# A change to a kernel

A Trainium2 kernel in Tile for eight cores. Each change is traced through the code before it is run; then its result is given, and at the end why.

## The inputs

From the reference program:

~~~python
D_MODEL = 1024
BATCH = 1
SEQ = 256
DEPTH = 4
N_MIXERS = 3
MOBA_HEADS = 8
MOBA_HEAD_DIM = D_MODEL // MOBA_HEADS
MOBA_BLOCK = 256
MOBA_TOPK = 3
MOBA_Q_BLOCK = 64
SCONV_WIDTH = 3
GDN_HEADS = 8
GDN_HEAD_DIM = D_MODEL // GDN_HEADS
GDN_CONV_WIDTH = 4
GDN_CHUNK = 64
FFN_DIM = 2816
FFN_CONV_WIDTH = 3
NORM_EPS = 1e-6
NEG_INF = -1e30
N_MOBA = (DEPTH + 2) // 3
N_SCONV = (DEPTH + 1) // 3
N_GDN = DEPTH // 3
kernel_name = 'hybrid_moba_shortconv_gdn_convffn'
_drawn_inputs = setup_float32
def setup_float32(seed: int = 0) -> dict:
    key = jax.random.key(0)
    ks = jax.random.split(key, 24)
    f32 = jnp.float32
    d = D_MODEL
    def dense(k, shape):
        return jax.random.normal(k, shape, f32) * (shape[-2] ** -0.5)
    def gain(k, shape):
        return 1.0 + 0.02 * jax.random.normal(k, shape, f32)
    def conv(k, shape):
        return jax.random.normal(k, shape, f32) * (shape[-2] ** -0.5)
    dt = jnp.exp(jax.random.uniform(ks[14], (N_GDN, GDN_HEADS), f32, math.log(1e-3), math.log(1e-1)))
    return {
        'x': jax.random.normal(ks[0], (BATCH, SEQ, d), f32),
        'mix_norm': gain(ks[1], (DEPTH, d)),
        'ffn_norm': gain(ks[2], (DEPTH, d)),
        'final_norm': gain(ks[3], (d,)),
        'moba_w_qkv': dense(ks[4], (N_MOBA, d, 3 * d)),
        'moba_w_o': dense(ks[5], (N_MOBA, d, d)),
        'sconv_w_in': dense(ks[6], (N_SCONV, d, 3 * d)),
        'sconv_conv': conv(ks[7], (N_SCONV, SCONV_WIDTH, d)),
        'sconv_w_out': dense(ks[8], (N_SCONV, d, d)),
        'gdn_w_in': dense(ks[9], (N_GDN, d, 4 * d + 2 * GDN_HEADS)),
        'gdn_conv': conv(ks[10], (N_GDN, GDN_CONV_WIDTH, 3 * d)),
        'gdn_a_log': jnp.log(jax.random.uniform(ks[11], (N_GDN, GDN_HEADS), f32, 1.0, 16.0)),
        'gdn_dt_bias': dt + jnp.log(-jnp.expm1(-dt)),
        'gdn_norm': gain(ks[12], (N_GDN, GDN_HEAD_DIM)),
        'gdn_w_o': dense(ks[13], (N_GDN, d, d)),
        'ffn_w_up': dense(ks[15], (DEPTH, d, 2 * FFN_DIM)),
        'ffn_conv': conv(ks[16], (DEPTH, FFN_CONV_WIDTH, 2 * FFN_DIM)),
        'ffn_w_down': dense(ks[17], (DEPTH, FFN_DIM, d)),
    }
def setup_float32(seed=0):
    import zlib
    import numpy as np
    out = dict(_drawn_inputs(seed))
    spreads = {}
    factors = {}
    for name, (base, spread) in spreads.items():
        noise = np.random.default_rng([zlib.crc32(name.encode()), seed]).standard_normal(out[name].shape)
        drawn = base * np.exp(spread * noise) if base else spread * noise
        out[name] = jnp.asarray(drawn.astype(out[name].dtype))
    for name, factor in factors.items():
        out[name] = (out[name] * factor).astype(out[name].dtype)
    return out
def setup_inputs():
    return {k: jnp.asarray(v).astype(jnp.bfloat16) for k, v in setup_float32(0).items()}
~~~

## The kernel

This version passes the check below. Parts that the changes do not touch are left out, as marked.

~~~python
import ml_dtypes
import numpy as np
import concourse.bass as bass
from concourse import mybir
BF = mybir.dt.bfloat16
F32 = mybir.dt.float32
ALU = mybir.AluOpType
AF = mybir.ActivationFunctionType
AX = mybir.AxisListType
D = 1024
SEQ = 256
NP = 2
PT = SEQ // NP
OT = PT // 8
FF = 2816
FS = FF // 8
OFF = (0, 128, 224)
EPS = 1e-6
NEG = -1e30
GROUPS = [list(range(8))]
LC = tuple(float(c) for c in np.polynomial.chebyshev.Chebyshev.interpolate(
    lambda t: np.log1p(t) / np.maximum(t, 1e-12), 4, domain=[0, 1]).convert(kind=np.polynomial.Polynomial).coef)
BIAS = 4.0
CORES = ("core_a", "core_b", "hbm")
def input_shard_spec():
    return {
        "moba_w_o": (None, CORES, None),
        "sconv_w_out": (None, CORES, None),
        "gdn_w_o": (None, CORES, None),
        "ffn_w_down": (None, CORES, None),
    }
def _tables():
    j = np.arange(128)[:, None]
    i = np.arange(128)[None, :]
    b16 = (i // 16 == j // 16) & (i != j)
    t = [np.where(i >= j, 0.0, NEG), np.where(j >= i, 0.0, NEG), b16 * -1.0, b16 * -1.0, (i == j) * 1.0, (i == j) * 1.0]
    for b in (16, 32, 64):
        t.append(((j // b == i // b + 1) & ((i // b) % 2 == 0)) * 1.0)
    return np.stack(t, axis=1).astype(ml_dtypes.bfloat16)
class LZ:
    def __init__(self, k, root, shape, fn, key=None):
        self.k, self.root, self.shape, self.fn, self.key = k, root, tuple(shape), fn, key
    def get(self):
        return self.fn()
    def __getitem__(self, i):
        return LZ(self.k, self.root, np.broadcast_to(np.int8(0), self.shape)[i].shape, lambda: self.fn()[i], self.key)
    def on(self, key):
        return LZ(self.k, self.root, self.shape, self.fn, key)
    def unsqueeze(self, i):
        sh = list(self.shape)
        sh.insert(i, 1)
        return LZ(self.k, self.root, sh, lambda: self.fn().unsqueeze(i), self.key)
    def to_broadcast(self, sh):
        return LZ(self.k, self.root, sh, lambda: self.fn().to_broadcast(sh), self.key)
    def rearrange(self, pat, **kw):
        lhs, rhs = pat.split("->")
        def parse(t):
            out, cur = [], None
            for w in t.replace("(", " ( ").replace(")", " ) ").split():
                if w == "(":
                    cur = []
                elif w == ")":
                    out.append(cur)
                    cur = None
                elif cur is None:
                    out.append([w])
                else:
                    cur.append(w)
            return out
        size = dict(kw)
        for grp, n in zip(parse(lhs), self.shape):
            free = [w for w in grp if w not in size]
            known = 1
            for w in grp:
                known *= size.get(w, 1)
            for w in free:
                size[w] = n // known
        sh = []
        for grp in parse(rhs):
            n = 1
            for w in grp:
                n *= size[w]
            sh.append(n)
        return LZ(self.k, self.root, sh, lambda: self.fn().rearrange(pat, **kw), self.key)
class Root:
    def __init__(self, kind, tag, nbufs, dt):
        self.kind, self.tag, self.nbufs, self.dt = kind, tag, nbufs, dt
        self.ops, self.last_w, self.readers = [], {}, {}
        self.last_any = None
        self.prev = None
class Op:
    def __init__(self, eng, dur, lat, fn, name):
        self.eng, self.dur, self.lat, self.fn, self.name = eng, dur, lat, fn, name
        self.preds, self.succs = {}, []
        self.new = []
        self.xfer = 0.0
        self.roots = []
class Eng:
    def __init__(self, k, name, real):
        self._k, self._n, self._r = k, name, real
    def __getattr__(self, f):
        def call(*a, **kw):
            return self._k.rec(self._n, self._r, f, a, kw)
        return call
class K:
    def __init__(self, tc, ins, outs):
        self.tc, self.nc, self.ins, self.out = tc, tc.nc, ins, outs[0]
        nc = self.nc
        self.n = 0
        self.ops, self.loads = [], []
        self.T, self.V, self.S, self.G = (Eng(self, n, e) for n, e in
                                          (("T", nc.tensor), ("V", nc.vector), ("S", nc.scalar), ("G", nc.gpsimd)))
        self.tagseq = {}
    def mk(self, kind, pool, shape, dt, name, tag, bufs):
        self.n += 1
        nm = f"{name}_{self.n}"
        root = Root(kind, tag, bufs, dt)
        cell = []
        def get():
            if not cell:
                cell.append(getattr(self, pool).tile(list(shape), dt, name=nm, tag=tag, bufs=bufs))
            return cell[0]
        q = self.tagseq.setdefault(tag, [])
        root.prev = q[-1] if q else None
        root.idx = len(q)
        q.append(root)
        return LZ(self, root, shape, get)
    def ps(self, p=None):
        p = self.p if p is None else p
        return self.mk("ps", "psum", [128, 512], F32, "ps", f"ps{p}", 4)
    def psb(self, p=None):
        p = self.p if p is None else p
        return self.mk("ps", "psum", [128, 1024], BF, "psb", f"ps{p}", 4)
    def w(self, shape, dt, tag, bufs=1):
        return self.mk("sb", "work", shape, dt, tag, f"{tag}_{self.p}", bufs)
    def c(self, shape, dt, name, tag=None):
        return self.mk("sb", "const", shape, dt, name, tag or name, 1)
    def link(self, op, reads, writes):
        for z in reads + writes:
            r = z.root
            if op not in r.ops:
                r.ops.append(op)
                op.roots.append(r)
        def dep(o, lat):
            if o is not op:
                op.preds[o] = max(op.preds.get(o, 0.0), lat)
        for z in reads:
            r = z.root
            if z.key is None:
                for o in r.last_w.values():
                    dep(o, o.lat)
            else:
                for kk in (z.key, None):
                    if kk in r.last_w:
                        dep(r.last_w[kk], r.last_w[kk].lat)
        for z in writes:
            r = z.root
            keys = list(set(r.last_w) | set(r.readers)) if z.key is None else [z.key, None]
            for kk in keys:
                if kk in r.last_w:
                    o = r.last_w[kk]
                    dep(o, 0.0 if o.eng == op.eng else o.lat)
                for o in r.readers.get(kk, ()):
                    dep(o, 0.0 if o.eng == op.eng else 0.1)
        for z in reads + writes:
            r = z.root
            if r.kind == "ps":
                o = r.last_any
                if o is not None and o.eng != op.eng:
                    dep(o, o.lat)
        for z in reads + writes:
            if z.root.kind == "ps":
                z.root.last_any = op
        for z in reads:
            z.root.readers.setdefault(z.key, []).append(op)
        for z in writes:
            r = z.root
            if z.key is None:
                r.last_w, r.readers = {None: op}, {}
            else:
                r.last_w[z.key] = op
                r.readers[z.key] = []
    def cost(self, eng, f, out, reads, kw):
        def size(z):
            n = 1
            for v in z.shape[1:]:
                n *= v
            return n
        n = size(out)
        if eng == "T":
            mv = kw.get("rhs", reads[0])
            n = size(mv)
            f32 = mv.root.dt == F32
            return max(0.027, n * 0.00049 + 0.003) * (4 if f32 else 1), 0.19
        ptr = sum(1 for a in ("scalar1", "scalar2", "scalar", "scale", "bias") if isinstance(kw.get(a), LZ))
        psum = any(z.root.kind == "ps" for z in reads)
        n = max([n] + [size(z) for z in reads if f == "tensor_reduce"])
        if eng == "V":
            per = 0.00104
            if f in ("tensor_scalar", "tensor_copy") and not psum and ptr == 0:
                per = 0.0005
            if f == "tensor_tensor_scan":
                per *= 1.9
            return 0.069 + n * per + (0.06 if ptr and n > 4 else 0), 0.14
        if eng == "S":
            return (0.051 if psum else 0.09) + n * 0.00083 + (0.09 if ptr else 0) + (0.093 if "accum_out" in kw else 0), 0.14
        if kw.get("op") is ALU.pow:
            return 0.66 if n > 1 else 0.505, 0.1
        if f == "tensor_tensor":
# ... lines 210 to 212 left out
        return 0.03 + n * 0.0015, 0.1
    def rec(self, eng, real, f, a, kw):
        res = lambda v: v.get() if isinstance(v, LZ) else v
        op = Op(eng, 0, 0, lambda: getattr(real, f)(*[res(v) for v in a], **{k: res(v) for k, v in kw.items()}), f)
        outs = [v for k, v in kw.items() if k in ("out", "accum_out") and isinstance(v, LZ)]
        ins_ = [v for k, v in kw.items() if k not in ("out", "accum_out") and isinstance(v, LZ)]
        if a:
            outs = [a[0]] + outs
            ins_ = [v for v in a[1:] if isinstance(v, LZ)] + ins_
        op.dur, op.lat = self.cost(eng, f, outs[0], ins_, kw)
        op.p = self.p
        self.link(op, ins_, outs)
        self.ops.append(op)
        return op
    def xchg(self, out, send, pattern, us):
        i = self.xi
        self.xi += 1
        def fn():
            cc = self.cc
            o, s = out.get(), send.get()
            inc = cc.remote_dma_broadcast_einops(o, s, remote_sem=cc.sems[i], **pattern)
            cc.wait_inc(cc.sems[i], inc, acquire=[o])
        op = Op("G", 0.09, 0.33, fn, "xchg")
        op.xfer = us
        op.p = self.p
        self.link(op, [send], [out])
        self.ops.append(op)
        return op
    def load(self, out, in_, us, eng="sync"):
        op = Op("SP", 0.05, 0.95, None, "load")
        op.xfer = us
        op.q = eng
        op.fn = lambda: getattr(self.nc, eng).dma_start(out=out.get(), in_=in_)
        self.link(op, [], [out])
        self.loads.append(op)
        return op
    def schedule(self):
        ops = self.ops
        allops = self.loads + ops
        for i, o in enumerate(allops):
            o.i = i
        for o in allops:
            for q in o.preds:
                q.succs.append(o)
        for o in ops:
            o.new = [r for r in o.roots if r.tag in self.tagseq and r.ops[0].name != "load"]
        order, st = [], {o: len(o.succs) for o in allops}
        stack = [o for o in allops if st[o] == 0]
        while stack:
            o = stack.pop()
            order.append(o)
            for q in o.preds:
                st[q] -= 1
                if st[q] == 0:
                    stack.append(q)
        for o in order:
            o.tail = o.dur + (o.xfer + 0.4 if o.name == "xchg" else 0) + max([s.tail + s.preds[o] for s in o.succs], default=0.0)
        for o in self.loads:
            o.start = o.fin = 0.0
        for it in range(4):
            self.simulate()
# ... lines 274 to 276 left out
    def simulate(self):
# ... lines 278 to 280 left out
        dma = 0.0
        for o in self.ops:
            npred[o] = sum(1 for q in o.preds if q.name != "load")
            if npred[o] == 0:
                cand[o.eng].append(o)
        left, done_t = len(self.ops), {}
        rleft = {}
        for o in self.ops + self.loads:
            for r in o.roots:
                if r not in rleft:
                    rleft[r] = len([q for q in r.ops if q.name != "load"])
        freed, alloc = {}, set()
        seq = 0
        tag_alloc = dict.fromkeys(self.tagseq, 0)
        def slot(o):
            t = 0.0
            for r in o.new:
                if r in alloc:
                    continue
                if tag_alloc[r.tag] < r.idx and o.name != "load":
                    if not all(x.ops[0].name == "load" for x in self.tagseq[r.tag][tag_alloc[r.tag]:r.idx]):
                        return None
                if r.idx >= r.nbufs:
                    seqs = self.tagseq[r.tag]
                    fr = sorted(freed[x] for x in seqs[:r.idx] if x in freed)
                    if len(fr) < r.idx - r.nbufs + 1:
                        return None
                    t = max(t, fr[r.idx - r.nbufs])
            return t
        while left:
            best = None
            for e, cs in cand.items():
                els = []
                for o in cs:
                    t = slot(o)
                    if t is None:
                        continue
                    for q, lat in o.preds.items():
                        t = max(t, q.fin + lat)
                    els.append((t, o))
                if not els:
                    continue
                te = max(free[e], min(t for t, _ in els))
                t, o = max(((t, o) for t, o in els if t <= te + 0.06), key=lambda x: x[1].tail + (BIAS if x[1].p == 0 else 0.0))
                ts = max(t, free[e])
                if best is None or ts < best[0]:
                    best = (ts, o)
            assert best is not None, "no instruction can run"
            ts, o = best
            cand[o.eng].remove(o)
            o.start, o.seq = ts, seq
            seq += 1
            free[o.eng] = ts + o.dur
            o.fin = ts + o.dur
            if o.name == "xchg":
                o.ds = max(ts + 0.45, dma)
                dma = o.fin = o.ds + o.xfer
            for r in o.new:
                if r not in alloc:
                    alloc.add(r)
                    tag_alloc[r.tag] = max(tag_alloc[r.tag], r.idx + 1)
            for r in o.roots:
                rleft[r] -= 1
                if rleft[r] == 0:
                    freed[r] = max(q.fin for q in r.ops) + 0.1
            for s in o.succs:
                if s.name == "load":
                    continue
                npred[s] -= 1
                if npred[s] == 0:
                    cand[s.eng].append(s)
            left -= 1
        self.freed = freed
        self.total = max(o.fin for o in self.ops)
    def place(self):
        busy = sorted((o.ds, o.ds + o.xfer) for o in self.ops if o.name == "xchg")
        t = 1.4
        j = 0
        for o in self.loads:
            rel = 0.0
            for r in o.roots:
                if r.idx >= r.nbufs:
                    old = self.tagseq[r.tag][r.idx - r.nbufs]
                    rel = max(rel, self.freed[old] + 0.3)
            for q, lat in o.preds.items():
                if q.name != "load":
                    rel = max(rel, q.fin + lat)
            t = max(t, rel + (1.3 if rel else 0))
            j = 0
            while j < len(busy):
                a, b = busy[j]
                if b <= t:
                    j += 1
                elif a >= t + o.xfer - 0.15:
                    break
                else:
                    t = b
                    j += 1
            o.start, o.fin = t, t + o.xfer
            t = o.fin
    def emit(self):
        evs = [(o.start, 1, o.seq, o) for o in self.ops]
        comp = sorted((o for o in self.ops if o.eng in "TVS"), key=lambda o: o.fin)
        prev = 0.0
        for i, o in enumerate(self.loads):
            want = o.start - 1.3
            a = None
            for c in comp:
                if c.fin > want:
                    break
                a = c
            if want < 3.0 or o.q != "sync":
                a = None
            o.anchor = a
            t = max(prev, want, max([q.fin for q in o.preds if q.name != "load"], default=0.0),
                    max([self.freed[r.prev] for r in o.roots if r.prev is not None and r.idx >= r.nbufs], default=0.0))
            if a is None and want < 3.0:
                t = -1.0
            first = min([s.start for s in o.succs], default=1e9)
            t = min(t, first - 1e-6)
            prev = t
            evs.append((t, 0, i, o))
        evs.sort(key=lambda e: e[:3])
        for t, _, _, o in evs:
            b = o.fn()
            if o.name == "load":
                if o.anchor is not None:
                    self.tc.add_manual_dep(b.ins, o.anchor.b.ins.name, mybir.DependencyInfo(
                        mybir.DependencyClass.Sync, mybir.DependencyReason.DATA), reason="pace weight loads")
            else:
                o.b = b
    def setup(self):
        nc, ins, G = self.nc, self.ins, self.G
        self.p = 0
        self.ident = self.c([128, 128], BF, "ident")
        G.memset(self.ident[:], 0.0)
        G.affine_select(out=self.ident[:], in_=self.ident[:], compare_op=ALU.not_equal, fill=1.0,
                        base=0, pattern=[[-1, 128]], channel_multiplier=1)
        self.mhalf = self.c([128, 2], F32, "mhalf")
        G.memset(self.mhalf[:], -0.5)
        self.identf = self.c([128, 128], F32, "identf")
        G.tensor_copy(out=self.identf[:], in_=self.ident[:])
        self.onesf = self.c([128, 128], F32, "onesf")
        G.memset(self.onesf[:], 1.0)
        self.onec = self.c([128, 2], BF, "onec")
        G.memset(self.onec.on(0)[:, 0:1], 1.0 / 1024.0)
        G.memset(self.onec.on(1)[:, 1:2], 1.0)
        pid = self.pid
        x = ins["x"]
        self.grow = self.c([44, 128], BF, "grow")
        self.growm = self.c([32, 128], BF, "growm")
        self.xrow = [self.c([128, D], BF, f"xrow{p}") for p in range(NP)]
        self.load(self.growm[:], ins["mix_norm"].rearrange("l (c n) -> (l c) n", n=128), 0.05, "scalar")
        self.load(self.xrow[0][:], x[0, 0:PT, :], 0.76)
        self.load(self.xrow[1][:], x[0, PT:2 * PT, :], 0.76, "scalar")
        self.wqkv, self.wo = [None, None], {}
        self.wup, self.wdn = [None] * 4, [None] * 4
        self.load_qkv(0)
        self.xown_r = self.c([32, D], BF, "xownr")
        for p in range(NP):
            self.load(self.xown_r.on(p)[p * OT:(p + 1) * OT, :],
                      x[0].rearrange("(p r t) d -> p (r t) d", p=NP, r=8)[p, bass.ds(pid * OT, OT), :], 0.1)
        self.load(self.grow.on(0)[0:32, :], ins["ffn_norm"].rearrange("l (c n) -> (l c) n", n=128), 0.05)
        self.load(self.grow.on(1)[32:40, :], ins["final_norm"].rearrange("(c n) -> c n", n=128), 0.01)
        self.load(self.grow.on(2)[40:43, :], ins["sconv_conv"][0][:, bass.ds(pid * 128, 128)], 0.01)
        self.load(self.grow.on(3)[43:44, :], ins["gdn_norm"][0:1, :], 0.01)
        slopes = nc.inline_tensor(np.array([[-(2.0 ** -(r + 1))] for r in range(8)], np.float32), name="slopes_tab")
        self.slope = self.c([128, 1], F32, "slope")
        self.load(self.slope[:], slopes[bass.ds(pid, 1), :].to_broadcast([128, 1]), 0.06)
        self.grow2 = self.c([84, 128], BF, "grow2")
        fc = ins["ffn_conv"].rearrange("l k (g n) -> (l k g) n", g=2)
        for j in range(3):
            self.load(self.grow2.on(j)[24 * j:24 * j + 24, :], fc[:, bass.ds(pid * FS + OFF[j], 128)], 0.04)
        gc = ins["gdn_conv"][0].rearrange("k (s n) -> (k s) n", s=3)
        self.load(self.grow2.on(3)[72:84, :], gc[:, bass.ds(pid * 128, 128)], 0.02)
        self.load_wo("moba0", "moba_w_o", 0)
        self.load_ffn(0)
        self.load_sc()
# ... lines 459 to 464 left out
    def load_qkv(self, j):
        self.wqkv[j] = self.c([128, 8, 3, 128], BF, "wqkv")
        src = self.ins["moba_w_qkv"][j].rearrange("(k p) (g n) -> p k g n", p=128, g=3)
        for g in (0, 2, 1):
            for h in range(2):
                self.load(self.wqkv[j].on((g, h))[:, 4 * h:4 * h + 4, g, :], src[:, 4 * h:4 * h + 4, g, bass.ds(self.pid * 128, 128)], 0.73)
    def load_wo(self, key, name, j):
        self.wo[key] = t = self.c([128, D], BF, f"wo_{name}")
        for h in range(2):
            self.load(t.on(h)[:, 512 * h:512 * h + 512], self.ins[name][j][:, 512 * h:512 * h + 512], 0.4)
# ... lines 475 to 487 left out
    def load_sc(self):
        self.wsc = self.c([128, 8, 3, 128], BF, "wsc")
        src = self.ins["sconv_w_in"][0].rearrange("(k p) (g n) -> p k g n", p=128, g=3)
        for g in (1, 2, 0):
            for h in range(2):
                self.load(self.wsc.on((g, h))[:, 4 * h:4 * h + 4, g, :], src[:, 4 * h:4 * h + 4, g, bass.ds(self.pid * 128, 128)], 0.73)
        self.load_wo("sconv", "sconv_w_out", 0)
# ... lines 495 to 513 left out
    def prep(self):
        T, V, G = self.T, self.V, self.G
        self.gT = self.c([128, 76], F32, "gT")
        pt = self.psb(0)
        T.transpose(pt[:, 0:32], self.growm[:], self.ident[0:32, 0:32])
        V.tensor_copy(out=self.gT.on(0)[:, 0:32], in_=pt[:, 0:32])
    def prep2(self):
        T, V, G = self.T, self.V, self.G
        pt = self.psb(0)
        T.transpose(pt[:, 0:44], self.grow[:], self.ident[0:44, 0:44])
        V.tensor_copy(out=self.gT.on(1)[:, 32:76], in_=pt[:, 0:44])
        self.xs = [self.c([128, 8, OT], F32, f"xs{p}") for p in range(NP)]
        pt = self.psb(1)
        for c in range(8):
            T.transpose(pt[:, c * 32:(c + 1) * 32], self.xown_r[:, c * 128:(c + 1) * 128], self.ident[0:32, 0:32])
        ptv = pt[:, 0:256].rearrange("p (c q t) -> p c q t", c=8, q=NP)
        for p in range(NP):
            V.tensor_copy(out=self.xs[p][:], in_=ptv[:, :, p, :])
        self.bias = self.c([128, NP, SEQ], BF, "abias")
        for p in range(NP):
            n = (p + 1) * PT
            self.p = p
            it = self.w([128, SEQ], F32, "pexp")
            G.iota(it[:, 0:n], pattern=[[-1, n]], base=p * PT, channel_multiplier=1, allow_small_or_imprecise_dtypes=True)
            b = self.bias.on(p)[:, p, 0:n]
            G.tensor_scalar(out=b, in0=it[:, 0:n], scalar1=self.slope[:, 0:1], scalar2=None, op0=ALU.mult)
            G.affine_select(out=b, in_=b, compare_op=ALU.is_ge, fill=NEG, base=p * PT, pattern=[[-1, n]], channel_multiplier=1)
    def prep3(self):
        T, V, G = self.T, self.V, self.G
        self.cT = self.c([128, 84], F32, "cT")
        pt = self.psb(0)
        T.transpose(pt[:, 0:84], self.grow2[0:84, :], self.ident[0:84, 0:84])
        V.tensor_copy(out=self.cT[:], in_=pt[:, 0:84])
        self.cTh = self.c([128, 84], F32, "cTh")
# ... lines 548 to 559 left out
        G.tensor_copy(out=self.sel16[:], in_=self.identf[0:OT, 0:OT].unsqueeze(1).to_broadcast([OT, 8, OT]))
    def diag(self, out, col, src):
        self.nd += 1
        if self.nd % 3:
            self.V.tensor_scalar(out=out, in0=self.ident[:], scalar1=src[:, col:col + 1], scalar2=None, op0=ALU.mult)
        else:
            self.S.activation(out=out, in_=self.ident[:], func=AF.Copy, scale=src[:, col:col + 1])
    def diag_ffn(self, l):
        self.dff[l] = self.c([128, 3, 6, 128], BF, f"dff{l % 2}")
        for g in range(2):
            for j in range(3):
                for k in range(3):
                    q = l * 6 + k * 2 + g
                    self.diag(self.dff[l].on((k, g, j))[:, k, g * 3 + j, :], 24 * j + q, self.cTh if g == 0 else self.cT)
    def diag_sc(self):
        self.dsc = self.c([128, 3, 128], BF, "dsc")
        for k in range(3):
            self.diag(self.dsc.on(k)[:, k, :], 72 + k, self.gT.on(1))
    def diag_gd(self):
        self.dgd = self.c([128, 4, 3, 128], BF, "dgd")
        for s in range(3):
            for k in range(4):
                self.diag(self.dgd.on((k, s))[:, k, s, :], 72 + k * 3 + s, self.cTh)
    def slot(self, p):
        i = self.nx[p] % 4
        self.nx[p] += 1
        b = self.xb[p]
        return LZ(self, self.ring(("x", p, i)), [128, 8, 128], lambda: b.get()[:, i])
    def rslot(self, p):
        i = self.nr[p] % 4
        self.nr[p] += 1
        b = self.rb[p]
        return LZ(self, self.ring(("r", p, i)), [128, 8, OT], lambda: b.get()[:, i])
    def ring(self, key):
        return self.rings.setdefault(key, Root("sb", key, 99, BF))
    def gather(self, send, r, us):
        self.xchg(r, send, dict(repeat="R p f -> S p R f"), us)
        return r
    def gbc(self, gi, n):
        g = self.gT.on(0 if gi < 4 else 1)
        return g[:, gi * 8:gi * 8 + 8].unsqueeze(2).to_broadcast([128, 8, n])
    def rsq(self, out, in_, n=1):
        np_ = out.shape[0]
        self.V.tensor_scalar(out=out, in0=in_, scalar1=EPS, scalar2=None, op0=ALU.add)
        self.G.tensor_tensor(out=out, in0=out, in1=self.mhalf[0:np_, 0:n], op=ALU.pow)
    def mm2(self, out, a, b):
        self.T.matmul(out, lhsT=a, rhs=b, start=True, stop=True)
    def first_norm(self, p):
        T, V, S = self.T, self.V, self.S
        xr = self.xrow[p]
        h = self.slot(p)
        for b in range(2):
            pt = self.psb()
            for c in range(4):
                T.transpose(pt[:, c * 128:(c + 1) * 128], xr[:, (4 * b + c) * 128:(4 * b + c + 1) * 128], self.ident[:])
            hv = h.on(b).rearrange("p r (c t) -> p c r t", c=8)
            if b == 0:
# ... lines 617 to 633 left out
    def reduce(self, p, rs, gi, last=False):
        T, V, S = self.T, self.V, self.S
        pr = self.ps()
        for r in range(8):
            T.matmul(pr[:, 0:128], lhsT=self.ident[:], rhs=rs[:, r, :], start=(r == 0), stop=(r == 7))
        xs = self.xs[p]
        x2 = xs[:].rearrange("p c t -> p (c t)")
# ... lines 641 to 664 left out
    def scale(self, out, in_, rb, n):
        self.V.tensor_tensor(out=out, in0=in_.rearrange("p (n t) -> p n t", n=n),
                             in1=rb.rearrange("p r t -> p (r t)").unsqueeze(1).to_broadcast([128, n, PT]), op=ALU.mult)
    def hc(self, h, c):
        return h[:, :, c * OT:(c + 1) * OT]
    def proj_w(self, h, wfun, ntile, out):
        for i in range(ntile):
            for k in range(8):
                self.T.matmul(out(i).rearrange("p (a b) -> p a b", a=8), lhsT=wfun(k, i), rhs=self.hc(h, k),
                              start=(k == 0), stop=(k == 7))
    def out_proj(self, p, lhs, rhs_list):
        send = self.w([128, 8, 128], BF, "ysend")
        for b in range(4):
            py = self.ps()
            for c2 in range(2):
                c = b * 2 + c2
                for j, rhs in enumerate(rhs_list):
                    self.T.matmul(py[:, c2 * 128:(c2 + 1) * 128], lhsT=lhs(j, c), rhs=rhs,
                                  start=(j == 0), stop=(j == len(rhs_list) - 1))
# ... lines 684 to 692 left out
    def ffn(self, l, p, hr):
        h, rb = hr
        V, S, T = self.V, self.S, self.T
        wup, wdn, ub = self.wup[l], self.wdn[l], self.ub[l % 2]
        t0 = 2 + p * PT
        prev = "z" if p == 0 else p - 1
        pc = []
        for g in range(2):
            pg = self.ps()
            self.proj_w(h, lambda k, i: wup.on((g, k // 2))[:, k, g, OFF[i]:OFF[i] + 128], 3, lambda i: pg[:, i * 128:(i + 1) * 128])
            self.scale(ub.on((p, g))[:, 3 * g:3 * g + 3, t0:t0 + PT], pg[:, 0:384], rb, 3)
        for g in range(2):
            o = self.ps()
            pc.append(o)
            for j in range(3):
                for k in range(3):
                    src = ub.on((p, g))[:, g * 3 + j, t0 - 2 + k:t0 - 2 + k + PT]
                    T.matmul(o[:, j * 128:(j + 1) * 128], lhsT=self.dff[l].on((k, g, j))[:, k, g * 3 + j, :],
                             rhs=src, start=(k == 0), stop=(k == 2))
# ... lines 712 to 721 left out
    def extra(self, out, read):
        for o in out.root.ops:
            if o.eng == "T":
                for q in read.root.last_w.get(read.key), :
                    if q is not None and q is not o:
                        o.preds[q] = max(o.preds.get(q, 0.0), q.lat)
                read.root.readers.setdefault(read.key, []).append(o)
    def moba(self, j, p, hr):
        h, rb = hr
        V, S, T = self.V, self.S, self.T
        w = self.wqkv[j]
        order = (0, 2, 1)
        pq = self.ps()
        self.proj_w(h, lambda k, i: w.on((order[i], k // 4))[:, k, order[i], :], 3, lambda i: pq[:, i * 128:(i + 1) * 128])
        kT, v = self.kT[j], self.v[j]
        qv = self.w([128, 2, 128], BF, "q")
# ... lines 738 to 742 left out
        s = self.ps()
        T.matmul(s[:, 0:n], lhsT=self.ident[:], rhs=self.bias.on(p)[:, p, 0:n], start=True, stop=False)
        T.matmul(s[:, 0:n], lhsT=q, rhs=kT[:, 0:n], start=False, stop=True)
        nm = self.w([128, 1], F32, "nm")
        V.tensor_reduce(out=nm[:], in_=s[:, 0:n], axis=AX.X, op=ALU.max, negate=True)
        pe = self.w([128, SEQ], F32, "pexp")
        ls = self.w([128, 1], F32, "ls")
        S.activation(out=pe[:, 0:n], in_=s[:, 0:n], func=AF.Exp, bias=nm[:, 0:1], accum_out=ls[:])
        rl = self.w([128, 1], F32, "rl")
        V.reciprocal(out=rl[:], in_=ls[:])
        pn = self.w([128, SEQ], BF, "pn")
        V.tensor_scalar(out=pn[:, 0:n], in0=pe[:, 0:n], scalar1=rl[:, 0:1], scalar2=None, op0=ALU.mult)
        pv = self.psb()
        T.transpose(pv[:, 0:128], vT, self.ident[:])
        S.activation(out=v.on(p)[:, p, :], in_=pv[:, 0:128], func=AF.Copy)
        pt = self.psb()
        for b in range(p + 1):
            T.transpose(pt[:, b * 128:(b + 1) * 128], pn[:, b * 128:(b + 1) * 128], self.ident[:])
        pT = self.w([128, SEQ], BF, "pT")
        V.tensor_copy(out=pT[:, 0:n], in_=pt[:, 0:n])
# ... lines 763 to 767 left out
        wo = self.wo[f"moba{j}"]
        return self.out_proj(p, lambda _, c: wo.on(c // 4)[:, c * 128:(c + 1) * 128], [o[:]])
    def sconv(self, p, hr):
        h, rb = hr
        V, T = self.V, self.T
        pp = self.ps()
        order = (1, 2, 0)
        self.proj_w(h, lambda k, i: self.wsc.on((order[i], k // 4))[:, k, order[i], :], 3, lambda i: pp[:, i * 128:(i + 1) * 128])
        cxb = self.w([128, 3, 128], BF, "act")
        self.scale(cxb[:], pp[:, 0:384], rb, 3)
        t0 = 2 + p * PT
        V.tensor_tensor(out=self.cx.on(p)[:, t0:t0 + PT], in0=cxb[:, 0, :], in1=cxb[:, 1, :], op=ALU.mult)
        pc = self.ps()
        for k in range(3):
            T.matmul(pc[:, 0:128], lhsT=self.dsc.on(k)[:, k, :], rhs=self.cx.on(p)[:, t0 - 2 + k:t0 - 2 + k + PT], start=(k == 0), stop=(k == 2))
        if p > 0:
            self.extra(pc, self.cx.on(p - 1))
        y = self.w([128, 128], BF, "o")
        V.tensor_tensor(out=y[:], in0=cxb[:, 2, :], in1=pc[:, 0:128], op=ALU.mult)
        wo = self.wo["sconv"]
        return self.out_proj(p, lambda _, c: wo.on(c // 4)[:, c * 128:(c + 1) * 128], [y[:]])
    def gdn_prep(self):
        G = self.G
        self.wbx = self.c([128, 8, 2, 128], BF, "wbx")
        selm = self.c([128, 16, 8], F32, "selm")
        G.tensor_tensor(out=selm[:], in0=self.wba[:].rearrange("p k (g r) -> p (k g) r", g=2),
                        in1=self.oht[:].unsqueeze(1).to_broadcast([128, 16, 8]), op=ALU.mult)
# ... lines 795 to 801 left out
        G.tensor_scalar(out=self.nega[:], in0=self.nega[:], scalar1=-1.0, scalar2=None, op0=ALU.mult)
        self.dtb = self.c([128, 1], F32, "dtb")
        G.tensor_copy(out=self.dtb[:], in_=self.gab.on(1)[:, 1:2])
    def gdn(self, p, hr):
        h, rb = hr
        V, S, T, G = self.V, self.S, self.T, self.G
        tab = self.tab
        pp = self.ps()
        self.proj_w(h, lambda k, i: self.wgd.on((i, k // 4))[:, k, i, :], 4, lambda i: pp[:, i * 128:(i + 1) * 128])
        pgt = self.ps()
        for g in range(2):
            for k in range(8):
                T.matmul(pgt[:, g * 128:(g + 1) * 128].rearrange("p (a b) -> p a b", a=8), lhsT=self.wbx[:, k, g, :],
                         rhs=self.hc(h, k), start=(k == 0), stop=(k == 7))
        t0 = 3 + p * PT
        gb = self.gbuf
        self.scale(gb.on(p)[:, :, t0:t0 + PT], pp[:, 0:384], rb, 3)
        pc = self.ps()
        for i in range(3):
            for k in range(4):
                T.matmul(pc[:, i * 128:(i + 1) * 128], lhsT=self.dgd.on((k, i))[:, k, i, :], rhs=gb.on(p)[:, i, t0 - 3 + k:t0 - 3 + k + PT],
                         start=(k == 0), stop=(k == 3))
        if p > 0:
# ... lines 825 to 835 left out
        zz = self.w([128, 128], F32, "zz")
        V.tensor_scalar(out=zz[:], in0=gl[:, 1, :], scalar1=self.dtb[:, 0:1], scalar2=0.0, op0=ALU.add, op1=ALU.max)
        y = self.w([128, 128], F32, "ylog")
        V.tensor_scalar(out=y[:], in0=u[:], scalar1=LC[4], scalar2=LC[3], op0=ALU.mult, op1=ALU.add)
# ... lines 840 to 849 left out
        V.tensor_tensor_scan(out=gc[:], data0=self.onesf[:], data1=zz[:], initial=0.0, op0=ALU.mult, op1=ALU.add)
        cols = self.w([128, 4], F32, "cols")
        cgc, cbe, ceg, cbg = (cols.on(i)[:, i:i + 1] for i in range(4))
        jk = self.w([128, 2, 128], F32, "jk")
        V.scalar_tensor_tensor(out=jk.on(0)[:, 0, :], in0=gc[:], scalar=1.0, in1=self.identf[:], op0=ALU.mult, op1=ALU.mult, accum_out=cgc)
# ... lines 855 to 861 left out
        G.tensor_tensor(out=db.on(0)[:, 0, :], in0=dec.on(0)[:, 0, :], in1=beta[:], op=ALU.mult)
# ... lines 863 to 873 left out
        self.rsq(rn[:], pn[:, 0:2], 2)
        ptr = self.psb()
        for i in range(3):
            T.transpose(ptr[:, i * 128:(i + 1) * 128], qs[:, i * 128:(i + 1) * 128], self.ident[:])
        qkt = self.w([128, 2, 128], BF, "qkt")
        V.tensor_scalar(out=qkt.on(0)[:, 0, :], in0=ptr[:, 0:128], scalar1=rn[:, 0:1], scalar2=128.0 ** -0.5, op0=ALU.mult, op1=ALU.mult)
        V.tensor_scalar(out=qkt.on(1)[:, 1, :], in0=ptr[:, 128:256], scalar1=rn[:, 1:2], scalar2=None, op0=ALU.mult)
        vbt = self.w([128, 128], BF, "vbt")
        V.tensor_scalar(out=vbt[:], in0=ptr[:, 256:384], scalar1=cbe, scalar2=None, op0=ALU.mult)
        pqk = self.psb()
        T.transpose(pqk[:, 0:128], qkt.on(0)[:, 0, :], self.ident[:])
        T.transpose(pqk[:, 128:256], qkt.on(1)[:, 1, :], self.ident[:])
        qk = self.w([128, 256], BF, "qk")
        V.tensor_copy(out=qk[:], in_=pqk[:, 0:256])
# ... lines 888 to 891 left out
        NN = self.w([128, 2, 128], F32, "NN")
# ... lines 893 to 895 left out
        Q = self.w([128, 2, 128], F32, "Q", 2)
        V.tensor_tensor(out=Q[:], in0=NN[:], in1=tab[:, 2:4, :], op=ALU.mult)
        P = self.w([128, 2, 128], F32, "P", 2)
        G.tensor_tensor(out=P[:], in0=Q[:], in1=tab[:, 4:6, :], op=ALU.add)
        ot = self.w([128, 3, 128], F32, "OT")
        G.tensor_tensor(out=ot[:], in0=NN[:, 1:2, :].to_broadcast([128, 3, 128]), in1=tab[:, 6:9, :], op=ALU.mult)
        for s in range(3):
# ... lines 903 to 905 left out
            Q = self.w([128, 2, 128], F32, "Q", 2)
# ... lines 907 to 912 left out
            P = P2
        for s in range(3):
            px = self.ps()
            self.mm2(px[:, 0:128], ot[:, s, :], P[:, 0, :])
            X = self.w([128, 128], F32, "X")
# ... lines 918 to 920 left out
            if s < 2:
# ... lines 922 to 924 left out
                P = P2
            else:
                TT = self.w([128, 128], BF, "TT")
# ... lines 928 to 931 left out
        G.tensor_scalar(out=gz[:], in0=gz[:], scalar1=self.gT.on(1)[:, 75:76], scalar2=0.5, op0=ALU.mult, op1=ALU.mult)
# ... lines 933 to 946 left out
        else:
# ... lines 948 to 959 left out
            pu = self.ps()
            T.matmul(pu[:, 0:128], lhsT=TT[:], rhs=vbt[:], start=True, stop=False)
            T.matmul(pu[:, 0:128], lhsT=wT[:], rhs=self.S1[:], start=False, stop=True)
            V.tensor_copy(out=vn[:], in_=pu[:, 0:128])
            po = self.ps()
            T.matmul(po[:, 0:128], lhsT=qd[:], rhs=self.S1[:], start=True, stop=False)
            T.matmul(po[:, 0:128], lhsT=at[:], rhs=vn[:], start=False, stop=True)
        ssj = self.w([128, 128], F32, "X")
        so = self.w([128, 1], F32, "so")
# ... lines 969 to 971 left out
        V.tensor_scalar(out=og[:], in0=po[:, 0:128], scalar1=so[:, 0:1], scalar2=None, op0=ALU.mult)
        pt = self.psb()
        T.transpose(pt[:, 0:128], og[:], self.ident[:])
        oT = self.w([128, 128], BF, "o")
        V.tensor_tensor(out=oT[:], in0=pt[:, 0:128], in1=gz[:], op=ALU.mult)
        wo = self.wo["gdn"]
        return self.out_proj(p, lambda _, c: wo.on(c // 4)[:, c * 128:(c + 1) * 128], [oT[:]])
    def finish(self, p, xg, rcol):
        pt = self.ps()
        self.mm2(pt[:, 0:128], xg[:].rearrange("p c t -> p (c t)"), self.identf[:])
        s = self.w([128, 128], BF, "hsend")
        self.V.tensor_scalar(out=s[:], in0=pt[:, 0:128], scalar1=rcol[:, 0:1], scalar2=None, op0=ALU.mult)
        return self.gather(s[:], self.slot(p), 0.73)
    def store(self, p, r):
        nc = self.nc
        dst = self.out[0].rearrange("(p r t) (c d) -> p c t r d", p=NP, r=8, c=8)[p]
        for c in range(8):
            (nc.sync if c % 2 else nc.scalar).dma_start(out=dst[c], in_=r.get()[c * OT:(c + 1) * OT])
    def build(self):
        self.setup()
        self.prep()
        self.nd = 0
        self.dff = [None] * 4
        hr = []
        for p in range(NP):
            self.p = p
            hr.append(self.first_norm(p))
        self.prep2()
        self.prep3()
        mix = [lambda p, h: self.moba(0, p, h), self.sconv, self.gdn, lambda p, h: self.moba(1, p, h)]
        def each(f):
            out = []
            for p in range(NP):
                self.p = p
                out.append(f(p))
            return out
        for l in range(4):
            if l == 1:
                self.diag_sc()
            if l == 2:
                self.diag_gd()
                self.gdn_prep()
            rs = each(lambda p: mix[l](p, hr[p]))
            hr = each(lambda p: self.reduce(p, rs[p], 4 + l))
            self.diag_ffn(l)
            rs = each(lambda p: self.ffn(l, p, hr[p]))
            hr = each(lambda p: self.reduce(p, rs[p], l + 1 if l < 3 else 8, last=(l == 3)))
        return each(lambda p: self.finish(p, *hr[p]))
    def run(self):
        tc, nc = self.tc, self.nc
        with tc.sbuf_pool(name="const", bufs=1) as self.const, \
                tc.sbuf_pool(name="work", bufs=1) as self.work, \
                tc.psum_pool(name="psum", bufs=4) as self.psum:
            NX = 8 * 3 * NP
            self.xb = [self.c([128, 4, 8, 128], BF, f"xb{p}") for p in range(NP)]
            self.rb = [self.c([128, 4, 8, OT], F32, f"rb{p}") for p in range(NP)]
            self.rings = {}
            self.nx, self.nr, self.xi = [0, 0], [0, 0], 0
            self.pid = nc.sync.partition_id()
            fin = self.build()
            self.schedule()
            with tc.manual_schedule():
                with tc.collective(replica_groups=GROUPS, shared_outs=[b.get()[:] for b in self.xb + self.rb], sems=NX) as self.cc:
                    self.emit()
                    for p in range(NP):
                        self.store(p, fin[p])
def kernel(tc, ins, outs):
    K(tc, ins, outs).run()
~~~

## The check

Each version is built for the chip and then run in the instruction-level simulator with its race detector on. The run must end, and the outputs must be finite and agree with the reference within bounds. A version can fail by a data race, a semaphore race, a deadlock, NaN or inf, wrong values, a read of memory that it has not written, or a refusal by the build. The simulator fills memory that was never written with NaN and refuses most reads of bytes that still belong to an earlier tile. Tile gives a tile its slot at its first write; tiles of one tag take their slots in the order in which the code first writes them, while other ready work may be reordered; a deadlock over slots is found when the kernel is built. The race detector takes semaphore waits and drains, with what follows from them, as order. Queue order serves between TensorE's matmuls and transposes, except in the row-tile case below; on another engine it does not order a compute instruction's write after an earlier compute instruction's read, whatever the distance. It also counts as data races, when nothing orders them, two engines on one PSUM bank and 32-partition quadrant, reads included; two matmuls from different row tiles of one tiling mode into one bank and quadrant; and two Pool instructions in which different Q7 cores both read or both write the same 16 partitions, the cores being counted from each operand's start partition. A wait on an engine's compute instruction covers its earlier compute instructions. Most reads of SBUF or PSUM bytes last written under another tensor's name are refused, padding included.

## Change 1, to the kernel above

~~~diff
--- before.py
+++ after.py
@@ -21,6 +21,7 @@
 LC = tuple(float(c) for c in np.polynomial.chebyshev.Chebyshev.interpolate(
     lambda t: np.log1p(t) / np.maximum(t, 1e-12), 4, domain=[0, 1]).convert(kind=np.polynomial.Polynomial).coef)
 BIAS = 4.0
+PSB = (4, 3)
 CORES = ("core_a", "core_b", "hbm")
 def input_shard_spec():
     return {
@@ -127,10 +128,10 @@
         return LZ(self, root, shape, get)
     def ps(self, p=None):
         p = self.p if p is None else p
-        return self.mk("ps", "psum", [128, 512], F32, "ps", f"ps{p}", 4)
+        return self.mk("ps", "psum", [128, 512], F32, "ps", f"ps{p}", PSB[p])
     def psb(self, p=None):
         p = self.p if p is None else p
-        return self.mk("ps", "psum", [128, 1024], BF, "psb", f"ps{p}", 4)
+        return self.mk("ps", "psum", [128, 1024], BF, "psb", f"ps{p}", PSB[p])
     def w(self, shape, dt, tag, bufs=1):
         return self.mk("sb", "work", shape, dt, tag, f"{tag}_{self.p}", bufs)
     def c(self, shape, dt, name, tag=None):
@@ -378,6 +379,33 @@
                     j += 1
             o.start, o.fin = t, t + o.xfer
             t = o.fin
+    def warm(self):
+        W, COLS, N = 0.853, 900, 256
+        pe = sorted((o for o in self.ops if o.eng == "T"), key=lambda o: o.start)
+        out = []
+        def fn():
+            return self.nc.tensor.matmul(self.scr.get()[:, 0:N], lhsT=self.ident.get()[:], rhs=self.warmrhs.get()[:], start=True, stop=True)
+        end = pe[-1].start
+        gaps, t = [], 2.6
+        cols = {}
+        for o in pe:
+            if o.start > t + 0.05:
+                gaps.append([t, o.start])
+            t = max(t, o.start + o.dur)
+            cols[int(o.start / W)] = cols.get(int(o.start / W), 0) + o.dur / 0.00051
+        for w in range(int(2.6 / W), int(end / W)):
+            need = COLS - cols.get(w, 0)
+            here = [[max(a, w * W), min(b, (w + 1) * W)] for a, b in gaps if a < (w + 1) * W and b > w * W]
+            while need > 0 and here:
+                g = max(here, key=lambda g: g[1] - g[0])
+                if g[1] - g[0] < 0.12:
+                    break
+                op = Op("T", 0.13, 0, fn, "warm")
+                op.start = g[0]
+                out.append((g[0] + 1e-4, op))
+                g[0] += 0.135
+                need -= N
+        return out
     def emit(self):
         evs = [(o.start, 1, o.seq, o) for o in self.ops]
         comp = sorted((o for o in self.ops if o.eng in "TVS"), key=lambda o: o.fin)
@@ -400,11 +428,12 @@
             t = min(t, first - 1e-6)
             prev = t
             evs.append((t, 0, i, o))
+        evs += [(t, 2, i, o) for i, (t, o) in enumerate(self.warm())]
         evs.sort(key=lambda e: e[:3])
         for t, _, _, o in evs:
             b = o.fn()
             if o.name == "load":
-                if o.anchor is not None:
+                if o.anchor is not None and hasattr(o.anchor, "b"):
                     self.tc.add_manual_dep(b.ins, o.anchor.b.ins.name, mybir.DependencyInfo(
                         mybir.DependencyClass.Sync, mybir.DependencyReason.DATA), reason="pace weight loads")
             else:
@@ -416,6 +445,9 @@
         G.memset(self.ident[:], 0.0)
         G.affine_select(out=self.ident[:], in_=self.ident[:], compare_op=ALU.not_equal, fill=1.0,
                         base=0, pattern=[[-1, 128]], channel_multiplier=1)
+        self.scr = self.mk("ps", "psum", [128, 512], F32, "scr", "scr", 1)
+        self.warmrhs = self.c([128, 256], BF, "warmrhs")
+        G.memset(self.warmrhs[:], 1.0)
         self.mhalf = self.c([128, 2], F32, "mhalf")
         G.memset(self.mhalf[:], -0.5)
         self.identf = self.c([128, 128], F32, "identf")
@@ -1021,7 +1053,7 @@
         tc, nc = self.tc, self.nc
         with tc.sbuf_pool(name="const", bufs=1) as self.const, \
                 tc.sbuf_pool(name="work", bufs=1) as self.work, \
-                tc.psum_pool(name="psum", bufs=4) as self.psum:
+                tc.psum_pool(name="psum", bufs=1) as self.psum:
             NX = 8 * 3 * NP
             self.xb = [self.c([128, 4, 8, 128], BF, f"xb{p}") for p in range(NP)]
             self.rb = [self.c([128, 4, 8, OT], F32, f"rb{p}") for p in range(NP)]
~~~

### Trace

1. Hunks in order.
- `PSB = (4, 3)` is a new constant.
- `ps` and `psb` take `PSB[p]` buffers: tag `ps0` keeps 4 and tag `ps1` goes from 4 to 3.
- `warm()` is new. It lists extra matmuls, lhsT `ident`, rhs `warmrhs`, out `scr[:, 0:256]`, placed in TensorE gaps after 2.6.
- `emit` appends these events with middle key 2, and the anchor dependency now also needs `hasattr(o.anchor, "b")`.
- `setup` adds PSUM tile `scr` (tag `scr`, 1 buffer) and SBUF tile `warmrhs` [128, 256] BF with a Pool memset.
- The PSUM pool default goes from `bufs=4` to `bufs=1`.

2. PSUM space. `[128, 512]` F32 is 2048 B per partition, and `[128, 1024]` BF is also 2048 B, so each is one bank. Before: 4 + 4 = 8 banks. After: 4 + 3 + 1 = 8. The Trainium skill's PSUM page gives 8 banks of 2 KiB. The pool default matters only to a tile with no count, and `mk` always passes `bufs=bufs`. It fits exactly.

3. Can three `ps1` buffers leave a schedule with a slot cycle? In `simulate`, `slot` returns None unless `len(fr) >= r.idx - r.nbufs + 1`. For idx 3 with nbufs 3, one earlier tile must be freed, and the start time is at least `fr[0]`. For idx 20, 18 of 20 must be freed, so at most two are live. A freed time is `max(q.fin ...) + 0.1`, so every last access of the freed tile starts, and is emitted, before the new first write, because `evs` is sorted by start. No emitted first write can wait on a later-emitted read.

4. Can `simulate` itself run dry and hit `assert best is not None`? Allocation follows code order within a tag, so the oldest unfinished instruction is blocked only if code-order liveness of `ps1` tiles exceeds 3.
- `ffn`: each `pg` is consumed by `scale`, then two `o` tiles live together: 2.
- - `moba`: `pq`, then `s`, then `pv` and `pt`, each read soon after: 1.
- `sconv`: `pp` ends at the scale, then `pc`: 1.
- `out_proj` and `reduce`: one printed tile at a time.
- `gdn`: `pp`, `pgt` and `pc` may overlap: 3, if the fourth quarter of `pp` is read late. For p = 1, `pu` is read into `vn` before `po` is made, so those two do not stack.

The lines of `gdn` at 825 to 835, 863 to 873, 903 to 905 and 907 to 912 are left out, so a fourth live tile there cannot be excluded. Nothing printed reaches four. This stays a residual risk.

5. Is `warmrhs` written before the first warm matmul is emitted? The memset is a recorded Pool op with p = 0 and no successor, since the warm matmuls are not in `self.ops`. Its tail is only its duration, 0.03 + 256 * 0.0015 = 0.414, if the general line of `cost` applies. Bias adds 4, but other setup ops have tails spanning the kernel, so Pool takes them first whenever they are ready.

The first warm event can be at 2.6001: `gaps, t = [], 2.6`, window int(2.6/0.853) = 3 runs from 2.559 to 3.412, and `max(a, w * W)` is 2.6. The memset must start before that.

6. Count the printed Pool work that does not wait for a load. `ident` memset and select: 0.444. `mhalf`: 0.033. `identf`: 0.222. `onesf`: 0.222. `onec`: two at 0.0315. The two iotas: 0.222 and 0.414. The `sel16` copy: 0.222. The sum is 1.84. Pads for `ub`, `cx` and `gbuf` are probably small but are in left-out lines, with about 0.75 of room. Latency holes such as the 0.1 between `identf` and its reader also admit the memset, because its ready time is 0. Ops needing `slope` or the norm statistics wait for loads, so they do not compete this early. The printed count puts the memset near 1.9 to 2.2, before 2.6. The margin is modest and depends partly on left-out lines.

7. `ident` as stationary operand: it is written by the memset and `affine_select`, both with very large tails, so by roughly 0.6, and never again. Real transposes read it from about 2.4. Both warm inputs are traced by Tile when `fn` runs, so the Pool-to-TensorE waits are generated.

8. Does a warm matmul inside another accumulation group spoil it? Its `start=True` clears written-bits. The PSUM page limits that clearing to the bank holding the output on the quadrants written. `scr` is its own bank while live, and its slot is never handed on as the tag has one tile. The real groups are in `ps0` and `ps1` banks, so a warm matmul between k = 3 and k = 4 of `proj_w` leaves the sum intact. Each warm matmul supplies its own lhsT.

9. Repeated writes to `scr`: all come from TensorE, K = 128 and M = 128, hence one full-array tile and not different row tiles. Queue order serves there. No other engine touches the bank, so no collision and no unwritten read arises. Shape: 256 columns of fp32 is 1024 B, under one bank; operands are bf16 in SBUF, legal.

10. The root of `scr` has no ops. `tagseq["scr"]` holds one entry and `tag_alloc` gets a zero; `rleft` visits only roots of real ops. `get()` creates the tile at the first warm event. The `Op` lacks `p` and `seq`, but the event is (t, 2, i, op), sorted on three keys, and `emit` reads only `fn` and `name` before setting `b`. Sound.

11. The window loop: `need` starts at most 900 and falls by 256, so at most four warm matmuls per window. Each trip either breaks at a remainder under 0.12 or advances 0.135. It ends. Warm work waits on nothing late, so delaying TensorE creates no cycle.

12. `hasattr(o.anchor, "b")`: a load pulled ahead by `first - 1e-6` may be emitted before its anchor. The dependency is then skipped. Its reason is pacing; data and slot waits come from Tile's own tracking. No correctness depends on it.

13. The changed timing may reorder exchanges. Semaphore index `i = self.xi` is fixed at recording, one per exchange, and ring positions are fixed by `slot` and `rslot`. The links still order ring reads and rewrites, so nothing there depends on the buffer count.

14. SBUF grows by 512 B per partition; the total cannot be formed from the printed lines.

15. Weighing. The riskiest new access is the read of `warmrhs` by the first warm matmul; the 2.6 floor, against the Pool count of step 6, closes it on the printed lines. Second is a fourth live `ps1` tile in `gdn`, which would stop the build. Neither follows from what is printed; the bank count is exact and `scr` is isolated. The forecast is that the version passes.

Verdict before the run: it passes the check (chance of passing: 83 in 100).

### Result

The version read memory that it had not written, or went out of bounds.

~~~text
concourse.bass_interp.WorkerFailure: Worker process crashed during simulation: 2 (exit code 1), 3 (exit code 1), 4 (exit code 1), 5 (exit code 1), 6 (exit code 1), 7 (exit code 1), 8 (exit code 1)
Worker 2 raised RuntimeError: Attempt to read data for sbuf tensor warmrhs_7_145 (id: 22) accessed memory that's uninitialized
(The other workers' errors are in this exception's `raised`, and on stderr.)
~~~

## Trying a fix

The message says that `warmrhs_7_145` was read while uninitialized: `mk` names the seventh tile `warmrhs_7`, and only the warm matmuls read it. Its sole writer, `G.memset(self.warmrhs[:], 1.0)`, is a recorded op without successors, since `warm()` builds its ops outside `self.ops`. Its `tail` is its own duration, so even with `BIAS` 4 Pool's long-tailed work goes first. Nothing bounds its start, while warm events may begin at 2.6001. `emit` sorts by start, so a warm matmul emitted first has no writer to wait on. Steps 5 and 6 rested on a count with left-out lines in it; the run refutes it. The repair must emit the write before every warm event. Writing at the head of `emit` guarantees this for any schedule; a later floor would give up gaps. `ident`, the other operand, has long-tailed writers.

~~~diff
--- before.py
+++ after.py
@@ -429,4 +429,5 @@
             prev = t
             evs.append((t, 0, i, o))
+        self.nc.vector.memset(self.warmrhs.get()[:], 1.0)
         evs += [(t, 2, i, o) for i, (t, o) in enumerate(self.warm())]
         evs.sort(key=lambda e: e[:3])
@@ -448,5 +449,4 @@
         self.scr = self.mk("ps", "psum", [128, 512], F32, "scr", "scr", 1)
         self.warmrhs = self.c([128, 256], BF, "warmrhs")
-        G.memset(self.warmrhs[:], 1.0)
         self.mhalf = self.c([128, 2], F32, "mhalf")
         G.memset(self.mhalf[:], -0.5)
~~~

The memset is now emitted before the event loop, so Tile sees the writer first and each warm matmul waits for it. It needs no load and no other tile. It sits first in the VectorE queue, outside the simulated plan, and adds no space. Removing the Pool op shifts the computed order slightly, which could disturb the three `ps1` buffers, though `simulate` respects them. A second fault hidden behind this early read remains possible but nothing printed points to one. Chance of passing: 86 in 100.

The patched version passed the check.

The run confirms that the read of `warmrhs` now has an earlier-traced write; the patched version was not run on a chip. The patch cures the fault, keeps the gaps and adds no surplus order. It gives up the memset's place in the simulated plan. The order of `ident` still rests on tails and the fixed 2.6, so a floor tied to its last write would mend that too. Moving the memset to VectorE and emitting it early were not tested apart.

## Why change 1 failed

The rule comes from the code: `emit` sorts events by start and calls `o.fn()` in that order, and Tile can order a read only after a write already traced. Before the change each compute reader was recorded, so `simulate` started it later than every compute writer to which `link` had tied it; warm matmuls bypass both.

On a chip (not run) stale bytes would reach only `scr`, which nothing reads, and written-bits of its own bank, as the Trainium skill's PSUM page limits them. Outputs would likely be unharmed: only the checker objects.

The trace in hindsight. Step 6 went wrong. Step 5 had the right question and even the low tail, but step 6 closed it with "The printed count puts the memset near 1.9 to 2.2, before 2.6", taking the pads as "probably small" though they were not counted. The sum 1.84 is right for the work listed; it does not bound from above the work that may go ahead of the memset. Which Pool operations did go ahead of it cannot be told from the printed lines.

The claim that latency holes "admit the memset, because its ready time is 0" does not follow either: `max(((t, o) for t, o in els if t <= te + 0.06), ...` gives the engine to the eligible operation of highest tail plus bias, so the memset yields to every such Pool operation that ranks above it. The printed code showed that nothing ties 2.6 to the memset, and step 15 should not have called the read closed. The last sentence of step 7 fails with it for `warmrhs`: Tile generates no wait for a write that it has not yet traced.

The residual slot risk of step 4 is not borne out: the patched version keeps `PSB = (4, 3)` and builds.

To carry over. When instructions are added outside a kernel's own dependency record and placed by a fixed time, check that each operand's write is emitted before the first added read of it; a write with no recorded reader may rank last on its engine.
